# A change to a kernel

A Trainium2 kernel in raw Bass. Each change is traced through the code before it is run; then its result is given, and at the end why.

## The inputs

From the reference program:

~~~python
D_MODEL = 1024
BATCH = 1
SEQ = 1024
DEPTH = 1
DEC_BATCH = 1
DEC_SEQ = 32
PAST_LEN = 256
CHUNK = 64
N_META = 16
HEAD_DIM = 64
A_HEADS = 8
A_KV_HEADS = 2
A_GROUP = A_HEADS // A_KV_HEADS
A_WINDOW = 128
A_WIN_CHUNKS = A_WINDOW // CHUNK
B_HEADS = 8
SB_BLOCK = 128
ROPE_THETA = 10000.0
N_GROUPS = 4
EXPERTS_PER_GROUP = 8
N_EXPERTS = N_GROUPS * EXPERTS_PER_GROUP
TOP_K = 2
D_EXPERT = 512
MOE_BLOCK = 128
LN_EPS = 1e-5
NEG_INF = -1e30
ALPHA = (2 * DEPTH) ** 0.25
BETA_INIT = (8 * DEPTH) ** -0.25
A_Q = A_HEADS * HEAD_DIM
A_KV = A_KV_HEADS * HEAD_DIM
B_W = B_HEADS * HEAD_DIM
OFF_QA = 0
OFF_KA = OFF_QA + A_Q
OFF_VA = OFF_KA + A_KV
OFF_QB = OFF_VA + A_KV
OFF_KB = OFF_QB + B_W
OFF_VB = OFF_KB + B_W
OFF_GA = OFF_VB + B_W
OFF_GB = OFF_GA + D_MODEL
IN_W = OFF_GB + D_MODEL
kernel_name = 'hybrid_swa_sink_stickbreak_hmoe_stream'
~~~

The reference program's inputs, by name, type and shape:

~~~text
x_prompt: float32 [1, 1024, 1024]
x_sample: float32 [1, 32, 1024]
cache_a_k: float32 [1, 1, 128, 2, 64]
cache_a_v: float32 [1, 1, 128, 2, 64]
cache_b_k: float32 [1, 1, 256, 8, 64]
cache_b_v: float32 [1, 1, 256, 8, 64]
meta_tokens: float32 [16, 1024]
w_in: float32 [1, 1024, 4352]
attn_sinks: float32 [1, 8]
w_oa: float32 [1, 512, 1024]
w_ob: float32 [1, 512, 1024]
w_out: float32 [1, 1024, 1024]
ln1_g: float32 [1, 1024]
ln1_b: float32 [1, 1024]
w_router_group: float32 [1, 1024, 4]
b_router_group: float32 [1, 4]
w_router_expert: float32 [1, 1024, 32]
b_router_expert: float32 [1, 32]
w_gate: float32 [1, 32, 1024, 512]
w_up: float32 [1, 32, 1024, 512]
w_down: float32 [1, 32, 512, 1024]
ln2_g: float32 [1, 1024]
ln2_b: float32 [1, 1024]
~~~

## The kernel

This version passes the check below. Parts that the changes do not touch are left out, as marked.

~~~python
from contextlib import ExitStack
import concourse.bass as bass
from concourse import mybir
ALU = mybir.AluOpType
ACT = mybir.ActivationFunctionType
AX = mybir.AxisListType
F32 = mybir.dt.float32
F32R = mybir.dt.float32r
I32 = mybir.dt.int32
U32 = mybir.dt.uint32
P = 128
D = 1024
SEQ, DEC, META, PAST = 1024, 32, 16, 256
TOK = SEQ + DEC + META
LIVE = SEQ + DEC
# ... lines 16 to 20 left out
NT = SEQ // P
AWIN = 128
NE, NG, EPG = 32, 4, 8
DE = 512
MAXBLK = NE + 2 * LIVE // P
ALPHA = 2.0 ** 0.25
EPS = 1e-5
NEG = -1e30
# ... lines 29 to 68 left out
TURNS.append(("w", NUNIT))
TURN_OF_W = {n: k for k, (what, n) in enumerate(TURNS) if what == "w"}
# ... lines 71 to 80 stand in the diff
K_IDENT, K_NTRI, K_NONES, K_SUP, K_ONES, K_MASK, K_ROT = (P * n for n in range(7))
K_BAND = 7 * P
K_SMASK = K_BAND + BAND
K_IOTA = K_SMASK + NH * DEC
K_TOK = K_IOTA + MAXBLK + 1
K_HALF = K_TOK + NTL
K_N = K_HALF + 1
def rows_of(t):
    return P if t < NT else DEC
def build(nc, io):
    with ExitStack() as ctx:
# ... lines 92 to 98 stand in the diff
            def __init__(self, base):
                self.at = base
            def take(self, name, shape, dt=F32):
                n = 4
                for k in shape[1:]:
                    n *= k
                t = nc.alloc_sbuf_tensor_at(name, shape, dt, offset=self.at)
                self.at += (n + 31) // 32 * 32
                assert self.at <= limit, (name, self.at, limit)
                return t
# ... lines 109 to 112 left out
        ps = ctx.enter_context(nc.psum_tensor("ps", [P, 8, 512], F32))
        keep = Region((nc.sbuf_base + 31) // 32 * 32)
        const = keep.take("const", [P, K_N])
        ident, ntri, nones, sup, ones, blkmask, rot = (const[:, k:k + P] for k in range(0, 7 * P, P))
# ... lines 117 to 119 left out
        iota = const[:, K_IOTA:K_IOTA + MAXBLK + 1]
# ... lines 121 to 191 left out
        xn = [r.take(f"xn{n}", [P, D]) for n in range(2)]
# ... lines 193 to 201 stand in the diff
        g2 = r.take("g2", [P, D])
        b2 = r.take("b2", [P, D])
        wr = r.take("wr", [P, KD, NR])
# ... lines 205 to 234 stand in the diff
        e_raw, e_hi, e_lo = map(list, zip(*[r.split(f"we{n}", [P, GC]) for n in range(2)]))
        assert r.at <= nc_u
# ... lines 237 to 251 left out
        tick = nc.alloc_sbuf_tensor_at("tick", [1, 1], F32, offset=scratch_end + 32)
# ... lines 253 to 258 left out
        def s(name):
            if name not in sems:
                sems[name] = sem(name)
            return sems[name]
# ... lines 263 to 270 stand in the diff
            return t.bitcast(F32)
        @block.sync
        def _(sp):
            for k in range(KD):
                sp.dma_start(xraw[:, k, :], io["xT"][:, k, :]).then_inc(s(f"k_in{k}"), 16)
                if k < 2:
                    sp.dma_start(wraw[k][:], io["w_u"][CHUNKS[k]]).then_inc(s(f"w_in{k}"), 16)
            sp.dma_start(const[:], io["const"]).then_inc(s("const_in"), 16)
            sp.dma_start(cos[:], io["cos"]).then_inc(s("const_in"), 16)
            sp.dma_start(sin[:], io["sin"]).then_inc(s("const_in"), 16)
            sp.dma_start(sinks[:], io["sinks"].partition_broadcast(P)).then_inc(s("const_in"), 16)
# ... lines 282 to 317 left out
            for k in range(KD):
                sp.dma_start(oraw[:, k, :], io["w_out"][k]).then_inc(s(f"k_in{k}"), 16)
                if k == 0:
                    for n in range(2):
                        sp.dma_start(xn[n][:], io["x_nat"][P * n:P * n + P, :]).then_inc(s(f"xn_in{n}"), 16)
# ... lines 323 to 330 stand in the diff
                sp.dma_start(h_rows[P * t:P * t + M, :], hkeep[0:M, t, :]).then_inc(s("rows_out"), 16)
# ... lines 332 to 335 left out
            def load_piece(e, n, q):
                c = slice(2 * PIECE * q, 2 * PIECE * q + 2 * PIECE)
                src = io["w_moe"][bass.ds(e, 1), n, :, c].rearrange("a p c -> (a p) c")
                sp.dma_start(e_raw[n][:, c], src).then_inc(s(E_IN[n][q]), 16)
# ... lines 340 to 354 left out
            for t in range(NTL):
# ... lines 356 to 362 stand in the diff
        @block.tensor
        def _(pe):
# ... lines 365 to 465 left out
            def a_values(n):
# ... lines 467 to 470 left out
                for t in range(nb + 1):
                    for g in range(2):
# ... lines 473 to 477 left out
                        last = pe.matmul(ps[rows, OUT_A, 0:P], v, x, start=t == 0, stop=t == nb,
                                         skip_group_check=True)
# ... lines 480 to 549 left out
            def b_values(n):
# ... lines 551 to 559 left out
                for t in range(hi - lo + (lo == 0)):
                    for a in range(2):
# ... lines 562 to 564 left out
                        last = pe.matmul(ps[rows, 6 + tile % 2, 0:P],
                                         vall_m[:, p, rows] if meta else vn[p % 2][:, lo + t, rows],
                                         x[0:META, :] if meta else x, start=opens(n) and t == 0, stop=meta,
                                         skip_group_check=True)
# ... lines 569 to 599 left out
            def s_values():
# ... lines 601 to 603 left out
                for a in range(2):
                    rows = slice(HD * a, HD * a + HD)
                    for m in range(PAIRS):
                        h = 2 * m + a
                        o = ps[rows, 6 + a, DEC * m:DEC * m + DEC]
                        for k, v in enumerate((cv_b[:, 0, HD * h:HD * h + HD], cv_b[:, 1, HD * h:HD * h + HD],
                                               vall_m[:, m, rows], vall_s[:, m, rows])):
                            at = P * (4 * a + k) + DEC * m
# ... lines 612 to 672 left out
            def route_logits(t):
                M = rows_of(t)
# ... lines 675 to 691 stand in the diff
                pe.wait_ge(s("ms_split"), t + 1)
                if t >= 2:
                    pe.wait_ge(s("r_added"), t - 1)
# ... lines 695 to 700 stand in the diff
                        o, cols = ps[0:M, 2 * n + c, :], slice(512 * c, 512 * c + 512)
                        pe.matmul(o, ms_hi[n][:, k, 0:M], ohi[:, k, cols], start=k == 0, stop=False)
                        pe.matmul(o, ms_hi[n][:, k, 0:M], olo[:, k, cols], start=False, stop=False)
                        last = pe.matmul(o, ms_lo[n][:, k, 0:M], ohi[:, k, cols], start=False, stop=k == KD - 1)
# ... lines 705 to 722 stand in the diff
                    last = pe.transpose(ps[:, 2 + k // 4, P * (k % 4):P * (k % 4) + P], xg[:, P * k:P * k + P], ident)
                last.then_inc(s("xb_tr"), 1)
            def turn_h(b, half):
                pe.wait_ge(s("hid"), 2 * b + (half + 1))
# ... lines 727 to 729 left out
            def block_mm(b, e, first):
                for half in range(2):
                    if not first:
                        pe.wait_ge(s("hid"), 2 * (b - 1) + (half + 1))
                    for k in range(KD):
                        if half == 0 and k == 0:
                            pe.wait_ge(s("xb_split"), 2 * b + 2)
                        if half == 1 and k == 5:
# ... lines 738 to 744 stand in the diff
                        last = pe.matmul(o, xb_lo[:, k, :], e_hi[half][:, c], start=False, stop=k == KD - 1)
                        if k in (3, 7):
                            last.then_inc(s(f"w_used{half}"), 1)
# ... lines 748 to 750 left out
                for k in range(4):
                    if k == 1:
# ... lines 753 to 759 stand in the diff
                        pe.matmul(o, hb_hi[:, k, :], e_lo[2][:, cols], start=False, stop=False)
                        last = pe.matmul(o, hb_lo[:, k, :], e_hi[2][:, cols], start=False, stop=k == 3)
# ... lines 762 to 771 left out
        def _(act):
# ... lines 773 to 934 left out
            def normalise(n, M, x):
# ... lines 936 to 948 stand in the diff
            for k in range(KD):
                act.wait_ge(s(f"k_in{k}"), 32)
                act.activation(ohi[:, k, :], oraw[:, k, :], ACT.Copy).then_inc(s("o_hi"), 1)
            for t in range(NTL):
                if t + 1 < NTL:
                    ms_round(t + 1)
# ... lines 955 to 964 stand in the diff
                for c in range(2):
                    act.activation(yb[:, 512 * c:512 * c + 512], ps[:, 5 + c, :], ACT.Copy).then_inc(s("y_read"), 1)
                act.wait_ge(s("y_read"), 2 * done)
                act.dma_start(y_rows[bass.ds(P * (done - 1), P), :], yb[:]).then_inc(s("rows_out"), 16)
            def round_third(n, e, pieces=range(4)):
                for q in pieces:
# ... lines 971 to 977 stand in the diff
                               ).then_inc(s("silu"), 1)
            def round_x(b):
                act.wait_ge(s("xb_tr"), b + 1)
                for c in range(2):
                    act.activation(xb_hi[:, 4 * c:4 * c + 4, :], ps[:, 2 + c, :].rearrange("p (k m) -> p k m", k=4),
                                   ACT.Copy).then_inc(s("xb_hi"), 1)
            def round_h(half, b):
                act.wait_ge(s("hb_tr"), 2 * b + (half + 1))
# ... lines 986 to 988 left out
            def new_expert(b, e, first):
                if not first:
                    round_third(0, e)
                    drain_y(b)
                    round_third(1, e)
                silu(0, b)
                if not first:
                    round_third(2, e, range(2))
                round_h(0, b)
                if not first:
                    round_third(2, e, range(2, 4))
                silu(1, b)
                round_x(b + 1)
                round_h(1, b)
            def more_blocks(e, b):
                last = act.value_load(last_blk[0:1, bass.ds(e, 1)], min_val=0, max_val=MAXBLK - 1)
                with act.If(last > b):
                    with act.Fori(b + 1, last + 1) as more:
                        drain_y(more)
                        silu(0, more)
                        round_h(0, more)
# ... lines 1010 to 1017 stand in the diff
            act.wait_ge(s("plan"), 3)
            more_blocks(0, 0)
# ... lines 1020 to 1036 left out
        def _(dve):
            steps = [0]
            def link(ins):
                steps[0] += 1
                ins.then_inc(s("dve_step"), 1)
                dve.wait_ge(s("dve_step"), steps[0])
# ... lines 1043 to 1216 left out
                mix_of(2 * i + 1, 1, False)
# ... lines 1218 to 1226 stand in the diff
                dve.tensor_tensor(ms_lo[n][:, :, 0:M], mT[:, :, P * t:P * t + M], as_f32(ms_hi[n][:, :, 0:M]),
                                  ALU.subtract).then_inc(s("ms_split"), 1)
            def stats(n, M, x):
# ... lines 1230 to 1235 left out
                dve.tensor_scalar(v[:, 2:3], v[:, 1:2], EPS, None, ALU.add).then_inc(s("var_out"), 1)
                dve.tensor_scalar(v[:, 3:4], v[:, 0:1], -1.0, None, ALU.mult).then_inc(s("var_out"), 1)
            def norm1(t):
# ... lines 1239 to 1242 left out
                dve.scalar_tensor_tensor(out=halves(h), in0=halves(xn[n][0:M, :]), scalar=ALPHA,
                                         in1=ps[0:M, 2 * n:2 * n + 2, :], op0=ALU.mult, op1=ALU.add
# ... lines 1245 to 1297 stand in the diff
                dve.tensor_tensor(olo[:, k, :], oraw[:, k, :], as_f32(ohi[:, k, :]), ALU.subtract
                                  ).then_inc(s("o_split"), 1)
            for t in range(NTL):
# ... lines 1301 to 1324 stand in the diff
            link(dve.tensor_tensor(cells, total[0:1, :].rearrange("p (o e) -> p o e", o=1).to_broadcast([1, NB1, NE]),
                                   iota[0:1, :].rearrange("p (b o) -> p b o", o=1).to_broadcast([1, NB1, NE]),
# ... lines 1327 to 1334 left out
            link(dve.scalar_tensor_tensor(out=blk[:, 3, :], in0=blk[:, 0, :], scalar=float(NTL),
                                          in1=blk[:, 2, :], op0=ALU.mult, op1=ALU.add))
# ... lines 1337 to 1352 stand in the diff
                    dve.wait_ge(s("hb_tr"), 2 * (b - 1) + (half + 1))
                c = slice(HH * half, HH * half + HH)
# ... lines 1355 to 1368 left out
            def new_expert(b, e):
                rest_third(0, e)
                rest_third(1, e)
                hidden(0, b, False)
                rest_third(2, e, range(1))
                rest_h(0, b)
                rest_third(2, e, range(1, 2))
                hidden(1, b, False)
                rest_third(2, e, range(2, 4))
                rest_h(1, b)
                rest_x(b + 1)
            def more_blocks(e, b):
                last = dve.value_load(last_blk[0:1, bass.ds(e, 1)], min_val=0, max_val=MAXBLK - 1)
                with dve.If(last > b):
                    with dve.Fori(b + 1, last + 1) as more:
                        hidden(0, more, False)
                        rest_h(0, more)
# ... lines 1386 to 1400 stand in the diff
            link(dve.tensor_tensor(own, onehot[:].rearrange("p t k e -> p (t k) e"),
# ... lines 1402 to 1416 stand in the diff
                if t >= 2:
                    dve.wait_ge(s(f"y_out{n}"), 16 * (t // 2))
                dve.tensor_tensor(on[n][0:M, :], yg[t % YB][0][0:M, :], b2[0:M, :], ALU.add).then_inc(s("out_done"), 1)
# ... lines 1420 to 1432 left out
        def _(pool):
            pool.wait_ge(s("rope_done"), 3 * NROPE)
            pool.tensor_copy(qas_s[:], U[:, C_QA:C_QA + 4, SAM:MET]).then_inc(s("as_staged"), 1)
            for i in range(NT):
                pool.wait_ge(s("a_qhi"), i + 1)
                pool.tensor_tensor(qal[i % 2][:], U[:, C_QA:C_QA + 4, P * i:P * i + P], as_f32(qah[i % 2][:]),
                                   ALU.subtract).then_inc(s("a_qlo"), 1)
            pool.wait_ge(s("a_out"), NUA + 1)
            for dst, src in ((ident_r, ident), (mask_r, blkmask)):
# ... lines 1442 to 1451 stand in the diff
                pool.tensor_tensor(v[:, 4:5], v[:, 2:3], const[0:M, K_HALF:K_HALF + 1], ALU.pow
                                   ).then_inc(s("rstd"), 1)
                pool.wait_ge(s("rstd"), 2 * n + 1)
                pool.tensor_tensor(v[:, 5:6], v[:, 3:4], v[:, 4:5], ALU.mult).then_inc(s("rstd"), 1)
# ... lines 1456 to 1468 stand in the diff
                rstd(t, M)
# ... lines 1470 to 1481 stand in the diff
                pool.tensor_tensor(tick[:], zero[0:1, :], zero[0:1, :], ALU.add).then_inc(s("pool_step"), 1)
            def fetch(b, first):
# ... lines 1484 to 1492 left out
                pool.indirect_dma_start(out=xg[:], out_offset=None, in_=h_rows,
                                        in_offset=bass.IndirectOffsetOnAxis(ap=idx[:, 0:1], axis=0)
                                        ).then_inc(s("x_got"), 16)
            def more_blocks(e, b):
                last = pool.value_load(last_blk[0:1, bass.ds(e, 1)], min_val=0, max_val=MAXBLK - 1)
# ... lines 1498 to 1504 stand in the diff
            more_blocks(0, 0)
            with pool.Fori(1, NE) as e:
# ... lines 1507 to 1512 left out
            def collect(t):
# ... lines 1514 to 1516 left out
                for k in range(2):
                    pool.indirect_dma_start(
                        out=yg[n][k][0:M, :], out_offset=None, in_=y_rows,
                        in_offset=bass.IndirectOffsetOnAxis(ap=ydest[0:M, t, k:k + 1], axis=0)
# ... lines 1521 to 1530 left out
def constants(np):
# ... lines 1532 to 1546 left out
    const = np.concatenate([np.asarray(c, np.float32) for c in cols], axis=1)
# ... lines 1548 to 1552 left out
def lay_out(np, x):
    a = {k: np.asarray(v) for k, v in x.items()}
    const, cos, sin = constants(np)
# ... lines 1556 to 1574 left out
    d["x_nat"] = np.concatenate([a["x_prompt"][0], a["x_sample"][0]])
    for k in ("ln1_g", "ln1_b", "ln2_g", "ln2_b"):
# ... lines 1577 to 1582 stand in the diff
    moe[:, 0:2] = gu.transpose(1, 4, 3, 2, 0, 5).reshape(NE, 2, P, GC)
# ... lines 1584 to 1587 left out
def kernel(**inputs):
# ... lines 1589 to 1593 left out
    io = {k: nc.dram_tensor(k, v.shape, mybir.dt.from_np(v.dtype), kind="ExternalInput").ap()
          for k, v in arrays.items()}
    for k, shape in _OUTS.items():
        io[k] = nc.dram_tensor(k, shape, F32, kind="ExternalOutput").ap()
# ... lines 1598 to 1605 left out
    return tuple(np.ascontiguousarray(x) for x in out)
~~~

## The check

Each version is built for the chip and then run in the instruction-level simulator with its race detector on. The run must end, and the outputs must be finite and agree with the reference within bounds. A version can fail by a data race, a semaphore race, a deadlock, NaN or inf, wrong values, a read of memory that it has not written, or a refusal by the build. The simulator fills memory that was never written with NaN and refuses most reads of bytes that still belong to an earlier tile. The race detector takes semaphore waits and drains, with what follows from them, as order. Queue order serves between TensorE's matmuls and transposes, except in the row-tile case below; on another engine it does not order a compute instruction's write after an earlier compute instruction's read, whatever the distance. It also counts as data races, when nothing orders them, two engines on one PSUM bank and 32-partition quadrant, reads included; two matmuls from different row tiles of one tiling mode into one bank and quadrant; and two Pool instructions in which different Q7 cores both read or both write the same 16 partitions, the cores being counted from each operand's start partition. A wait on an engine's compute instruction covers its earlier compute instructions. Most reads of SBUF or PSUM bytes last written under another tensor's name are refused, padding included.

## Change 1, to the kernel above

~~~diff
--- before.py
+++ after.py
@@ -71,10 +71,12 @@
 TURN_OF_V = {p: k for k, (what, p) in enumerate(TURNS) if what == "v"}
 NTL = NT + 1
 NR = NG + NE
-VROWS = NTL * P
 GC = KD * DE
 SILU_SET = "silu_and_others"
-TABR = NE * NTL // 3
+NCOL = NE * NTL
+BATCH = [(0, 4), (4, 7), (7, NTL)]
+RING = 4
+PLACES = 64
 PIECE = GC // 4
 YB = 5
 HH = DE // 2
@@ -92,7 +94,6 @@
         def sem(name):
             return ctx.enter_context(nc.semaphore(name))
         limit = nc.sbuf_usable_end
-        tok_table = nc.dram_tensor("tok_table", [NE * VROWS, 1], I32, kind="Internal").ap()
         h_rows = nc.dram_tensor("h_rows", [LIVE, D], F32, kind="Internal").ap()
         y_rows = nc.dram_tensor("y_rows", [MAXBLK * P, D], F32, kind="Internal").ap()
         class Region:
@@ -193,9 +194,10 @@
         hT = r.take("hT", [P, KD, P])
         g1 = r.take("g1", [P, D])
         assert r.at <= work
-        tab_i = r.take("tab_i", [TABR, 3, P], I32)
-        tab_f = r.take("tab_f", [TABR, 3, P])
-        tokens = r.take("tokens", [P, NE * NTL], I32)
+        tokens = r.take("tokens", [P, NCOL], I32)
+        at_col = [r.take(f"at_col{n}", [P, NCOL]) for n in range(RING)]
+        count = r.take("count", [P, NCOL])
+        seen = [r.take(f"seen{n}", [P, NE]) for n in range(len(BATCH) + 1)]
         assert r.at <= work
         r = Region(after_m)
         b1 = r.take("b1", [P, D])
@@ -205,30 +207,35 @@
         rbias = r.take("rbias", [P, NR])
         bn = r.take("bn", [P, 2, 6])
         mv = [r.take(f"mv{n}", [P, 6]) for n in range(2)]
-        rt = r.take("rt", [P, 16 * 8])
-        el = r.take("el", [P, NG, EPG])
-        elm = r.take("elm", [P, NG, EPG])
-        gi = r.take("gi", [P, 8], U32)
-        ei = r.take("ei", [P, 8], U32)
+        lg = r.take("lg", [P, NTL, NR])
+        falling = r.take("falling", [P, EPG])
+        gtop, elow, etop, e2top, gsum, eden = (r.take(n, [P, NTL, 1]) for n in ("gtop", "elow", "etop", "e2top", "gsum",
+                                                                               "eden"))
+        gd, gm, gsel, gexp = (r.take(n, [P, NTL, NG]) for n in ("gd", "gm", "gsel", "gexp"))
+        elm = r.take("elm", [P, 4, NG, EPG])
+        ed, em, ed2 = (r.take(n, [P, 4, EPG]) for n in ("ed", "em", "ed2"))
+        eoh = r.take("eoh", [P, 4, 2, EPG])
+        erank = r.take("erank", [P, NTL, 2])
+        gap, second = (r.take(n, [P, NTL, 1]) for n in ("gap", "second"))
         onehot = r.take("onehot", [P, NTL, 2, NE])
-        chosen = r.take("chosen", [P, NE])
-        seen = r.take("seen", [P, NE])
-        posx = r.take("posx", [P, 2, NE])
+        chosen = r.take("chosen", [P, NTL, NE])
+        posx = r.take("posx", [P, 4, 2, NE])
         exk = r.take("exk", [P, NTL, 2])
         loc = r.take("loc", [P, NTL, 2])
         prow = r.take("prow", [P, NTL, 2])
-        vdest = r.take("vdest", [P, NTL, 2], I32)
-        tokid = r.take("tokid", [P, NTL], I32)
-        zeros_i = r.take("zeros_i", [P, NE * VROWS // P], I32)
+        tile_i = r.take("tile_i", [P, NTL, 2], I32)
+        tile_f = r.take("tile_f", [P, NTL, 2])
+        slot = r.take("slot", [P, NTL, 2])
+        colx = r.take("colx", [P, NTL, 2])
+        at_slot = [r.take(f"at_slot{n}", [P, P]) for n in range(RING)]
         cnt_i = r.take("cnt_i", [P, NE], I32)
         nblk = r.take("nblk", [P, NE])
-        cum = [r.take(f"cum{n}", [P, NE]) for n in range(2)]
+        cum = [r.take("cum", [P, NE])]
         first_row = r.take("first_row", [P, NE])
         blk = r.take("blk", [1, 4, MAXBLK + 1])
         blk_i = r.take("blk_i", [1, 2, MAXBLK + 1], I32)
         last_blk = r.take("last_blk", [1, NE], I32)
         yfirst = r.take("yfirst", [P, 2 * NTL])
-        ydest_done = r.take("ydest_done", [P, 1])
         ydest = r.take("ydest", [P, NTL, 2], I32)
         scratch_end = r.at
         r = Region(base)
@@ -263,8 +270,6 @@
         E_IN = [("g_in0", "w_in0"), ("g_in1", "w_in1"), ("g_in2", "g_in3")]
         E_IN_BEFORE = [(16 * KD, 16 * (NCH // 2)), (16 * KD, 16 * (NCH // 2)), (16 * KD, 0)]
         block = ctx.enter_context(nc.Block())
-        def col(M, n, a, b):
-            return rt[0:M, 8 * n + a:8 * n + b]
         def halves(t):
             return t.rearrange("p (a c) -> p a c", a=2)
         def as_f32(t):
@@ -323,8 +328,7 @@
                     for dst, src in ((g1, "ln1_g"), (b1, "ln1_b"), (g2, "ln2_g"), (b2, "ln2_b"), (rbias, "b_r")):
                         sp.dma_start(dst[:], io[src].partition_broadcast(P)).then_inc(s("ln_in"), 16)
                     sp.dma_start(wr[:], io["w_r"]).then_inc(s("ln_in"), 16)
-            sp.wait_ge(s("zeros"), 1)
-            sp.dma_start(tok_table.rearrange("(p c) o -> p (c o)", p=P), zeros_i[:]).then_inc(s("stored"), 16)
+                    sp.dma_start(count[:], io["count"].partition_broadcast(P)).then_inc(s("ln_in"), 16)
             for t in range(NTL):
                 M = rows_of(t)
                 sp.wait_ge(s("h_done"), t + 1)
@@ -356,7 +360,7 @@
                 M = rows_of(t)
                 sp.wait_ge(s("out_done"), t + 1)
                 sp.dma_start(io["y"][P * t:P * t + M, :], on[t % 2][0:M, :]).then_inc(s(f"y_out{t % 2}"), 16)
-            sp.wait_ge(s("stored"), 16 * 3)
+            sp.wait_ge(s("stored"), 16 * 2)
             sp.wait_ge(s("a_stored"), 16 * 2)
             sp.wait_ge(s("y_out0"), 16 * ((NTL + 1) // 2))
             sp.wait_ge(s("y_out1"), 16 * (NTL // 2))
@@ -675,17 +679,33 @@
                 pe.wait_ge(s("hT_out"), 2 * t + 2)
                 if t:
                     pe.wait_ge(s("r_read"), t)
+                done = sum(t > t1 for _, t1 in BATCH)
+                if done:
+                    pe.wait_ge(s("r_loc"), done)
                 for k in range(KD):
                     last = pe.matmul(ps[0:M, 6, 0:NR], hT[:, k, 0:M], wr[:, k, :], start=k == 0, stop=k == KD - 1)
                 last.then_inc(s("r_mm"), 1)
-            def route_places(t):
-                M = rows_of(t)
-                pe.wait_ge(s("r_chosen"), t + 1)
-                if t:
-                    pe.wait_ge(s("r_seen"), t)
-                pe.matmul(ps[0:M, 7, 0:NE], sup[0:M, 0:M], chosen[0:M, :], start=True, stop=False)
-                pe.matmul(ps[0:M, 7, 0:NE], ones[:, 0:M], seen[:], start=False, stop=True).then_inc(s("r_pos"), 1)
-            pe.wait_ge(s("ln_in"), 16 * 6)
+            def route_places(b):
+                t0, t1 = BATCH[b]
+                o = ps[:, 6, PLACES:PLACES + NE * (t1 - t0)]
+                pe.wait_ge(s("r_chosen"), b + 1)
+                later = [(chosen[:, t, :], t + 1) for t in range(t0, t1 - 1)]
+                if b:
+                    later.insert(0, (seen[b], t0))
+                last = pe.matmul(o, sup, chosen[:, t0:t1, :].rearrange("p t e -> p (t e)"), start=True,
+                                 stop=not later, skip_group_check=True)
+                for n, (x, t) in enumerate(later):
+                    last = pe.matmul(o[:, NE * (t - t0):].rearrange("p (t e) -> p t e", e=NE), ones,
+                                     x.rearrange("p (o e) -> p o e", o=1).to_broadcast([P, t1 - t, NE]), start=False,
+                                     stop=n == len(later) - 1, skip_group_check=True)
+                last.then_inc(s("r_pos"), 1)
+            def fill_tokens(n0, n1):
+                for n in range(n0, n1):
+                    M = rows_of(n // 2)
+                    pe.wait_ge(s("r_onehot"), n + 1)
+                    pe.matmul(ps[:, 7, 0:NCOL], at_slot[n % RING][0:M, :], at_col[n % RING][0:M, :], start=n == 0,
+                              stop=n == 2 * NTL - 1, skip_group_check=True).then_inc(s("r_filled"), 1)
+            pe.wait_ge(s("ln_in"), 16 * 7)
             pe.wait_ge(s("m_read"), 3 * KD + 2)
             for t in range(NTL):
                 M, n = rows_of(t), t % 2
@@ -695,6 +715,10 @@
                 for k in range(KD):
                     if t == 0:
                         pe.wait_ge(s("o_split"), k + 1)
+                    elif k == 3 and t in (6, 7):
+                        fill_tokens(4 * (t - 6), 4 * (t - 5))
+                    elif k == 4 and t in (5, 8):
+                        route_places((t - 5) // 3)
                     elif k == 7:
                         turn_rows(t - 1)
                     for c in range(2):
@@ -705,18 +729,13 @@
                 last.then_inc(s("o_mm"), 1)
                 if t:
                     route_logits(t - 1)
-                if t >= 2:
-                    route_places(t - 2)
+            fill_tokens(8, 12)
             turn_rows(NTL - 1)
+            fill_tokens(12, 14)
             route_logits(NTL - 1)
-            route_places(NTL - 2)
-            route_places(NTL - 1)
-            pe.wait_ge(s("r_seen"), NTL)
-            pe.matmul(ps[:, 0, 0:NE], ones, seen[:], start=True, stop=True).then_inc(s("r_count"), 1)
-            pe.wait_ge(s("tokens"), 1)
-            for g in range(3):
-                last = pe.transpose(ps[:, 1, TABR * g:TABR * g + TABR], tab_f[:, g, :], ident[0:TABR, 0:TABR])
-            last.then_inc(s("tab_tr"), 1)
+            route_places(2)
+            pe.matmul(ps[:, 0, 0:NE], ones, seen[3][:], start=True, stop=True).then_inc(s("r_count"), 1)
+            fill_tokens(14, 18)
             def turn_x(b):
                 pe.wait_ge(s("x_got"), 16 * b + 16)
                 for k in range(KD):
@@ -738,7 +757,7 @@
                             turn_h(b, 0)
                         if k % 2 == 0:
                             q = k // 2
-                            pe.wait_ge(s("e_split"), 12 * e + (4 * half + q + 1))
+                            pe.wait_ge(s("e_split"), 8 * e + (4 * half + q + 1))
                         o, c = ps[:, half, :], slice(2 * HH * k, 2 * HH * k + 2 * HH)
                         pe.matmul(o, xb_hi[:, k, :], e_hi[half][:, c], start=k == 0, stop=False)
                         pe.matmul(o, xb_hi[:, k, :], e_lo[half][:, c], start=False, stop=False)
@@ -753,7 +772,7 @@
                         turn_h(b, 1)
                     if k % 2 == 0:
                         pe.wait_ge(s("hb_split"), 2 * b + (k // 2 + 1))
-                    pe.wait_ge(s("e_split"), 12 * e + (8 + k + 1))
+                    pe.wait_ge(s("d_split"), 4 * e + (k + 1))
                     for c in range(2):
                         o, cols = ps[:, 5 + c, :], slice(D * k + 512 * c, D * k + 512 * c + 512)
                         pe.matmul(o, hb_hi[:, k, :], e_hi[2][:, cols], start=k == 0, stop=False)
@@ -936,13 +955,12 @@
                 act.wait_ge(s("rstd"), 2 * n + 2)
                 act.activation(x, x, ACT.Identity, bias=mv[n % 2][0:M, 5:6], scale=mv[n % 2][0:M, 4:5]
                                ).then_inc(s("normed"), 1)
-            def route_exp(t):
-                M = rows_of(t)
-                act.wait_ge(s("r_nmax"), t + 1)
-                act.activation(col(M, 4, 0, 4), col(M, 0, 0, 4), ACT.Exp, bias=col(M, 3, 0, 1),
-                               accum_out=col(M, 5, 0, 1)).then_inc(s("r_exp"), 1)
-                act.wait_ge(s("r_gap"), t + 1)
-                act.activation(col(M, 7, 0, 1), col(M, 6, 0, 1), ACT.Exp).then_inc(s("r_exp"), 1)
+            def route_exp(b):
+                t0, t1 = BATCH[b]
+                act.wait_ge(s("r_less"), b + 1)
+                act.activation(gexp[:, t0:t1, :], gd[:, t0:t1, :], ACT.Exp).then_inc(s("r_exp"), 1)
+                act.wait_ge(s("r_gap"), b + 1)
+                act.activation(second[:, t0:t1, :], gap[:, t0:t1, :], ACT.Exp).then_inc(s("r_exp"), 1)
             act.wait_ge(s("m_out"), 3 * KD + 1)
             act.preload_act_table_set("exp_and_others")
             ms_round(0)
@@ -955,10 +973,9 @@
                 if t:
                     hT_drain(t - 1)
                 normalise(t, rows_of(t), hkeep[0:rows_of(t), t, :])
-                if t:
-                    route_exp(t - 1)
+                if t in (5, 8):
+                    route_exp((t - 5) // 3)
             hT_drain(NTL - 1)
-            route_exp(NTL - 1)
             def drain_y(done):
                 act.wait_ge(s("w_used2"), KD + 2 * done)
                 act.wait_ge(s("rows_out"), 16 * (NTL - 1) + 16 * done)
@@ -971,7 +988,7 @@
                     if q % 2 == 0:
                         act.wait_ge(s(E_IN[n][q // 2]), E_IN_BEFORE[n][q // 2] + 16 * e + 16)
                     c = slice(PIECE * q, PIECE * q + PIECE)
-                    act.activation(e_hi[n][:, c], e_raw[n][:, c], ACT.Copy).then_inc(s("e_hi"), 1)
+                    act.activation(e_hi[n][:, c], e_raw[n][:, c], ACT.Copy).then_inc(s("d_hi" if n == 2 else "e_hi"), 1)
             def silu(half, b):
                 act.wait_ge(s(f"w_used{half}"), KD + 2 + 2 * b)
                 act.activation(sg[:, HH * half:HH * half + HH], ps[:, half, 0:HH], ACT.Silu
@@ -1010,8 +1027,9 @@
                         silu(1, more)
                         round_x(more + 1)
                         round_h(1, more)
-            for n in range(3):
+            for n in (2, 0, 1):
                 round_third(n, 0)
+            route_exp(2)
             act.preload_act_table_set(SILU_SET)
             round_x(0)
             new_expert(0, 0, True)
@@ -1218,9 +1236,7 @@
             mix_of(KD - 2, 0, False)
             mix_of(KD - 1, 1, True)
             dve.wait_ge(s("m_out"), 3 * KD + 1)
-            link(dve.memset(rt[:], -3e38))
-            link(dve.memset(seen[:], 0.0))
-            link(dve.memset(onehot[:], 0.0))
+            link(dve.memset(lg[:], 0.0))
             def ms_rest(t):
                 M, n = rows_of(t), t % 2
                 dve.wait_ge(s("ms_hi"), t + 1)
@@ -1245,53 +1261,102 @@
                                          ).then_inc(s("r_added"), 1)
                 dve.wait_ge(s("r_added"), t + 1)
                 stats(t, M, h)
-            def route(t):
+            def take_logits(t):
                 M = rows_of(t)
                 dve.wait_ge(s("r_mm"), t + 1)
-                link(dve.tensor_tensor(col(M, 0, 0, NG), ps[0:M, 6, 0:NG], rbias[0:M, 0:NG], ALU.add))
-                dve.tensor_tensor(el[0:M].rearrange("p g e -> p (g e)"), ps[0:M, 6, NG:NR], rbias[0:M, NG:NR],
-                                  ALU.add).then_inc(s("r_read"), 1)
-                link(dve.max(col(M, 1, 0, 8), col(M, 0, 0, 8)))
-                link(dve.max_index(gi[0:M, :], col(M, 1, 0, 8), col(M, 0, 0, 8)))
-                dve.tensor_scalar(col(M, 3, 0, 1), col(M, 1, 0, 1), -1.0, None, ALU.mult).then_inc(s("r_nmax"), 1)
-                link(dve.tensor_copy(col(M, 2, 0, 1), gi[0:M, 0:1]))
-                link(dve.tensor_scalar(col(M, 8, 0, NG), iota[0:M, 0:NG], col(M, 2, 0, 1), None, ALU.is_equal))
-                dve.wait_ge(s("r_read"), t + 1)
-                link(dve.tensor_tensor(elm[0:M], el[0:M],
-                                       col(M, 8, 0, NG).rearrange("p (g o) -> p g o", o=1).to_broadcast([M, NG, EPG]),
+                dve.tensor_tensor(lg[0:M, t, :], ps[0:M, 6, 0:NR], rbias[0:M, :], ALU.add).then_inc(s("r_read"), 1)
+            def spread(x, shape):
+                return x.to_broadcast(shape)
+            def first_top(out, m, diff, n, T):
+                order = falling[:, EPG - n:EPG].rearrange("p (o c) -> p o c", o=1).to_broadcast([P, T, n])
+                link(dve.scalar_tensor_tensor(out=m, in0=diff, scalar=0.0, in1=order, op0=ALU.is_equal, op1=ALU.mult))
+                link(dve.tensor_reduce(out, m, AX.X, ALU.max))
+                return order
+            def route(b):
+                t0, t1 = BATCH[b]
+                T, t = t1 - t0, slice(t0, t1)
+                dve.wait_ge(s("r_read"), t1)
+                link(dve.tensor_reduce(gtop[:, t, :], lg[:, t, 0:NG], AX.X, ALU.max))
+                dve.tensor_tensor(gd[:, t, :], lg[:, t, 0:NG], gtop[:, t, :].to_broadcast([P, T, NG]), ALU.subtract
+                                  ).then_inc(s("r_less"), 1)
+                dve.wait_ge(s("r_less"), b + 1)
+                order = first_top(gtop[:, t, :], gm[:, t, :], gd[:, t, :], NG, T)
+                link(dve.tensor_tensor(gsel[:, t, :], order, gtop[:, t, :].to_broadcast([P, T, NG]), ALU.is_equal))
+                if t1 == NTL:
+                    for p in (DEC, 2 * DEC):
+                        last = dve.memset(gsel[p:2 * p, NT, :], 0.0)
+                    link(last)
+                mine = gsel[:, t, :].rearrange("p t (g o) -> p t g o", o=1).to_broadcast([P, T, NG, EPG])
+                link(dve.tensor_tensor(elm[:, 0:T], lg[:, t, NG:NR].rearrange("p t (g e) -> p t g e", g=NG), mine,
                                        ALU.mult))
-                link(dve.tensor_reduce(col(M, 9, 0, EPG), elm[0:M].rearrange("p g e -> p e g"), AX.X, ALU.add))
-                link(dve.max(col(M, 10, 0, 8), col(M, 9, 0, 8)))
-                link(dve.max_index(ei[0:M, :], col(M, 10, 0, 8), col(M, 9, 0, 8)))
-                dve.tensor_tensor(col(M, 6, 0, 1), col(M, 10, 1, 2), col(M, 10, 0, 1), ALU.subtract
-                                  ).then_inc(s("r_gap"), 1)
-                link(dve.tensor_copy(col(M, 11, 0, 2), ei[0:M, 0:2]))
-                link(dve.tensor_scalar(col(M, 12, 0, 1), col(M, 2, 0, 1), float(EPG), None, ALU.mult))
-                link(dve.tensor_scalar(exk[0:M, t, :], col(M, 11, 0, 2), col(M, 12, 0, 1), None, ALU.add))
+                link(dve.tensor_reduce(ed[:, 0:T, :], elm[:, 0:T].rearrange("p t g e -> p t e g"), AX.X, ALU.add))
+                link(dve.tensor_reduce(etop[:, t, :], ed[:, 0:T, :], AX.X, ALU.max))
+                link(dve.tensor_tensor(ed[:, 0:T, :], ed[:, 0:T, :], etop[:, t, :].to_broadcast([P, T, EPG]),
+                                       ALU.subtract))
+                order = first_top(erank[:, t, 0:1], em[:, 0:T, :], ed[:, 0:T, :], EPG, T)
+                link(dve.tensor_tensor(eoh[:, 0:T, 0, :], order, erank[:, t, 0:1].to_broadcast([P, T, EPG]),
+                                       ALU.is_equal))
+                link(dve.scalar_tensor_tensor(out=ed2[:, 0:T, :], in0=eoh[:, 0:T, 0, :], scalar=NEG,
+                                              in1=ed[:, 0:T, :], op0=ALU.mult, op1=ALU.add))
+                dve.tensor_reduce(gap[:, t, :], ed2[:, 0:T, :], AX.X, ALU.max).then_inc(s("r_gap"), 1)
+                dve.wait_ge(s("r_gap"), b + 1)
+                link(dve.tensor_tensor(ed2[:, 0:T, :], ed2[:, 0:T, :], gap[:, t, :].to_broadcast([P, T, EPG]),
+                                       ALU.subtract))
+                order = first_top(erank[:, t, 1:2], em[:, 0:T, :], ed2[:, 0:T, :], EPG, T)
+                link(dve.tensor_tensor(eoh[:, 0:T, 1, :], order, erank[:, t, 1:2].to_broadcast([P, T, EPG]),
+                                       ALU.is_equal))
                 for k in range(2):
-                    link(dve.tensor_scalar(onehot[0:M, t, k, :], iota[0:M, 0:NE], exk[0:M, t, k:k + 1], None,
-                                           ALU.is_equal))
-                if t:
-                    place(t - 1)
-                dve.tensor_tensor(chosen[0:M, :], onehot[0:M, t, 0, :], onehot[0:M, t, 1, :], ALU.add
-                                  ).then_inc(s("r_chosen"), 1)
-                dve.wait_ge(s("r_exp"), 2 * t + 2)
-                link(dve.tensor_scalar(col(M, 13, 0, 1), col(M, 7, 0, 1), 1.0, None, ALU.add))
-                link(dve.tensor_tensor(col(M, 13, 1, 2), col(M, 13, 0, 1), col(M, 5, 0, 1), ALU.mult))
-                link(dve.reciprocal(prow[0:M, t, 0:1], col(M, 13, 1, 2)))
-                link(dve.tensor_tensor(prow[0:M, t, 1:2], prow[0:M, t, 0:1], col(M, 7, 0, 1), ALU.mult))
-            def place(t):
-                M = rows_of(t)
-                dve.wait_ge(s("r_chosen"), t + 1)
-                dve.wait_ge(s("r_pos"), t + 1)
-                link(dve.tensor_tensor(posx[0:M], onehot[0:M, t],
-                                       ps[0:M, 7, 0:NE].rearrange("p (o e) -> p o e", o=1).to_broadcast([M, 2, NE]),
-                                       ALU.mult))
-                link(dve.tensor_reduce(loc[0:M, t, :], posx[0:M], AX.X, ALU.add))
-                dve.scalar_tensor_tensor(out=vdest[0:M, t, :], in0=exk[0:M, t, :], scalar=float(VROWS),
-                                         in1=loc[0:M, t, :], op0=ALU.mult, op1=ALU.add).then_inc(s("r_dest"), 1)
-                dve.tensor_tensor(seen[0:M, :], seen[0:M, :], chosen[0:M, :], ALU.add).then_inc(s("r_seen"), 1)
-                dve.wait_ge(s("r_seen"), t + 1)
+                    link(dve.tensor_tensor(
+                        onehot[:, t, k, :].rearrange("p t (g e) -> p t g e", g=NG), mine,
+                        eoh[:, 0:T, k, :].rearrange("p t (o e) -> p t o e", o=1).to_broadcast([P, T, NG, EPG]), ALU.mult))
+                dve.tensor_tensor(chosen[:, t, :], onehot[:, t, 0, :], onehot[:, t, 1, :], ALU.add
+                                  ).then_inc(s("r_all"), 1)
+                dve.wait_ge(s("r_all"), b + 1)
+                if b:
+                    link(dve.tensor_reduce(seen[b + 1][:], chosen[:, t, :].rearrange("p t e -> p e t"), AX.X, ALU.add))
+                    dve.tensor_tensor(seen[b + 1][:], seen[b + 1][:], seen[b][:], ALU.add).then_inc(s("r_chosen"), 1)
+                else:
+                    dve.tensor_reduce(seen[1][:], chosen[:, t, :].rearrange("p t e -> p e t"), AX.X, ALU.add
+                                      ).then_inc(s("r_chosen"), 1)
+                link(dve.tensor_scalar(elow[:, t, :], gtop[:, t, :], -float(EPG), float(EPG * (NG + 1)), ALU.mult,
+                                       ALU.add))
+                link(dve.tensor_tensor(exk[:, t, :], elow[:, t, :].to_broadcast([P, T, 2]), erank[:, t, :],
+                                       ALU.subtract))
+            def place(b):
+                t0, t1 = BATCH[b]
+                T, t = t1 - t0, slice(t0, t1)
+                at = ps[:, 6, PLACES:PLACES + NE * T].rearrange("p (t o e) -> p t o e", t=T, o=1)
+                dve.wait_ge(s("r_pos"), b + 1)
+                dve.tensor_tensor(posx[:, 0:T], onehot[:, t], at.to_broadcast([P, T, 2, NE]), ALU.mult
+                                  ).then_inc(s("r_loc"), 1)
+                dve.wait_ge(s("r_loc"), b + 1)
+                link(dve.tensor_reduce(loc[:, t, :], posx[:, 0:T], AX.X, ALU.add))
+                link(dve.tensor_copy(tile_i[:, t, :], loc[:, t, :]))
+                link(dve.tensor_scalar(tile_i[:, t, :], tile_i[:, t, :], 7, None, ALU.arith_shift_right))
+                link(dve.tensor_copy(tile_f[:, t, :], tile_i[:, t, :]))
+                link(dve.scalar_tensor_tensor(out=slot[:, t, :], in0=tile_f[:, t, :], scalar=-float(P), in1=loc[:, t, :],
+                                              op0=ALU.mult, op1=ALU.add))
+                link(dve.scalar_tensor_tensor(out=colx[:, t, :], in0=exk[:, t, :], scalar=float(NTL),
+                                              in1=tile_f[:, t, :], op0=ALU.mult, op1=ALU.add))
+            def mark(n0, n1):
+                for n in range(n0, n1):
+                    t, k, M = n // 2, n % 2, rows_of(n // 2)
+                    if n >= RING:
+                        dve.wait_ge(s("r_filled"), n - RING + 1)
+                    dve.tensor_scalar(at_slot[n % RING][0:M, :], count[0:M, 0:P], slot[0:M, t, k:k + 1], None,
+                                      ALU.is_equal)
+                    dve.tensor_scalar(at_col[n % RING][0:M, :], count[0:M, :], colx[0:M, t, k:k + 1],
+                                      const[0:M, K_TOK + t:K_TOK + t + 1], ALU.is_equal, ALU.mult
+                                      ).then_inc(s("r_onehot"), 1)
+            def weights(b):
+                t0, t1 = BATCH[b]
+                t = slice(t0, t1)
+                dve.wait_ge(s("r_exp"), 2 * b + 2)
+                link(dve.tensor_reduce(gsum[:, t, :], gexp[:, t, :], AX.X, ALU.add))
+                link(dve.scalar_tensor_tensor(out=eden[:, t, :], in0=second[:, t, :], scalar=1.0, in1=gsum[:, t, :],
+                                              op0=ALU.add, op1=ALU.mult))
+                link(dve.reciprocal(prow[:, t, 0:1], eden[:, t, :]))
+                link(dve.tensor_tensor(prow[:, t, 1:2], prow[:, t, 0:1], second[:, t, :], ALU.mult))
             ms_rest(0)
             for k in range(KD):
                 dve.wait_ge(s("o_hi"), k + 1)
@@ -1301,24 +1366,35 @@
                 if t + 1 < NTL:
                     ms_rest(t + 1)
                 if t == 0:
-                    dve.wait_ge(s("ln_in"), 16 * 6)
+                    dve.wait_ge(s("ln_in"), 16 * 7)
+                    for k in range(EPG):
+                        last = dve.memset(falling[:, k:k + 1], float(EPG - k))
+                    link(last)
+                if t in (5, 8):
+                    place((t - 5) // 3)
                 norm1(t)
                 if t:
-                    route(t - 1)
-            route(NTL - 1)
-            place(NTL - 1)
+                    take_logits(t - 1)
+                if t in (4, 7):
+                    route((t - 4) // 3)
+                if t in (5, 8):
+                    mark(*((0, 4) if t == 5 else (8, 14)))
+                    weights((t - 5) // 3)
+                if t == 6:
+                    mark(4, 8)
+            take_logits(NTL - 1)
+            route(2)
+            place(2)
+            mark(14, 18)
             dve.wait_ge(s("r_count"), 1)
             link(dve.tensor_scalar(cnt_i[:], ps[:, 0, 0:NE], float(P - 1), None, ALU.add))
             link(dve.tensor_scalar(cnt_i[:], cnt_i[:], 7, None, ALU.arith_shift_right))
             link(dve.tensor_copy(nblk[:], cnt_i[:]))
             link(dve.tensor_scalar(nblk[:], nblk[:], 1.0, None, ALU.max))
-            link(dve.tensor_copy(cum[0][:], nblk[:]))
-            a, d = 0, 1
-            while d < NE:
-                link(dve.tensor_tensor(cum[1 - a][:, d:], cum[a][:, d:], cum[a][:, :NE - d], ALU.add))
-                link(dve.tensor_copy(cum[1 - a][:, :d], cum[a][:, :d]))
-                a, d = 1 - a, 2 * d
-            total = cum[a]
+            total = cum[0]
+            link(dve.tensor_tensor_scan(total[:], ones[:, 0:NE], nblk[:], 0.0, ALU.mult, ALU.add))
+            dve.wait_ge(s("r_filled"), 2 * NTL)
+            dve.tensor_copy(tokens[:], ps[:, 7, 0:NCOL]).then_inc(s("tokens"), 1)
             dve.tensor_scalar(last_blk[:], total[0:1, :], -1.0, None, ALU.add).then_inc(s("plan"), 1)
             NB1 = MAXBLK + 1
             cells = cmp[0:1, 0:NB1 * NE].rearrange("p (b e) -> p b e", e=NE)
@@ -1337,16 +1413,15 @@
             dve.tensor_copy(blk_i[:, 0, :], blk[:, 0, :]).then_inc(s("plan"), 1)
             dve.tensor_scalar(blk_i[:, 1, :], blk[:, 3, :], float(NE * NTL - 1), None, ALU.min
                               ).then_inc(s("plan"), 1)
-            dve.wait_ge(s("tab_in"), 16)
-            dve.tensor_copy(tab_f[:], tab_i[:]).then_inc(s("tokens"), 1)
-            dve.wait_ge(s("tab_tr"), 1)
-            dve.tensor_copy(tokens[:], ps[:, 1, 0:NE * NTL]).then_inc(s("tokens"), 1)
             def rest_third(n, e, pieces=range(4)):
                 for q in pieces:
-                    dve.wait_ge(s("e_hi"), 12 * e + (4 * n + q + 1))
+                    if n == 2:
+                        dve.wait_ge(s("d_hi"), 4 * e + (q + 1))
+                    else:
+                        dve.wait_ge(s("e_hi"), 8 * e + (4 * n + q + 1))
                     c = slice(PIECE * q, PIECE * q + PIECE)
                     dve.tensor_tensor(e_lo[n][:, c], e_raw[n][:, c], as_f32(e_hi[n][:, c]), ALU.subtract
-                                      ).then_inc(s("e_split"), 1)
+                                      ).then_inc(s("d_split" if n == 2 else "e_split"), 1)
             def hidden(half, b, first):
                 dve.wait_ge(s("silu"), 2 * b + (half + 1))
                 if not first:
@@ -1386,15 +1461,21 @@
                         hidden(1, more, False)
                         rest_x(more + 1)
                         rest_h(1, more)
+            rest_third(2, 0)
             rest_third(0, 0)
             rest_third(1, 0)
             rest_x(0)
-            rest_third(2, 0)
             hidden(0, 0, True)
             rest_h(0, 0)
             hidden(1, 0, True)
             rest_x(1)
             rest_h(1, 0)
+            weights(2)
+            more_blocks(0, 0)
+            with dve.Fori(1, NE) as e:
+                b = dve.value_load(last_blk[0:1, bass.ds(e - 1, 1)], min_val=0, max_val=MAXBLK - 2) + 1
+                new_expert(b, e)
+                more_blocks(e, b)
             link(dve.tensor_tensor(first_row[:], total[:], nblk[:], ALU.subtract))
             link(dve.tensor_scalar(first_row[:], first_row[:], float(P), None, ALU.mult))
             own = cmp[:, 0:NTL * 2 * NE].rearrange("p (a e) -> p a e", e=NE)
@@ -1402,15 +1483,8 @@
                                    first_row[:].rearrange("p (o e) -> p o e", o=1).to_broadcast([P, 2 * NTL, NE]),
                                    ALU.mult))
             link(dve.tensor_reduce(yfirst[:], own, AX.X, ALU.add))
-            for t in range(NTL):
-                M = rows_of(t)
-                link(dve.tensor_tensor(ydest[0:M, t, :], yfirst[0:M, 2 * t:2 * t + 2], loc[0:M, t, :], ALU.add))
-            dve.tensor_copy(ydest_done[:], total[:, 0:1]).then_inc(s("ydest"), 1)
-            more_blocks(0, 0)
-            with dve.Fori(1, NE) as e:
-                b = dve.value_load(last_blk[0:1, bass.ds(e - 1, 1)], min_val=0, max_val=MAXBLK - 2) + 1
-                new_expert(b, e)
-                more_blocks(e, b)
+            dve.tensor_tensor(ydest[:].rearrange("p t k -> p (t k)"), yfirst[:], loc[:].rearrange("p t k -> p (t k)"),
+                              ALU.add).then_inc(s("ydest"), 1)
             def shift2(t):
                 M, n = rows_of(t), t % 2
                 dve.wait_ge(s("gained"), NTL + t + 1)
@@ -1442,10 +1516,7 @@
                 last = pool.tensor_copy(dst[:], src)
             last.then_inc(s("b_vstaged"), 1)
             pool.wait_ge(s("w_used2"), KD)
-            pool.memset(zeros_i[:], 0).then_inc(s("zeros"), 1)
-            pool.tensor_copy(tokid[:], const[:, K_TOK:K_TOK + NTL]).then_inc(s("pool_step"), 1)
-            pool.wait_ge(s("pool_step"), 1)
-            pool.wait_ge(s("stored"), 16 * 3)
+            pool.memset(tick[:], 0.0).then_inc(s("pool_step"), 1)
             def rstd(n, M):
                 v = mv[n % 2][0:M]
                 pool.wait_ge(s("var_out"), 2 * n + 2)
@@ -1456,13 +1527,6 @@
             def gain(n, x, g):
                 pool.wait_ge(s("normed"), n + 1)
                 pool.tensor_tensor(x, x, g, ALU.mult).then_inc(s("gained"), 1)
-            def enter(t):
-                M = rows_of(t)
-                pool.wait_ge(s("r_dest"), t + 1)
-                for k in range(2):
-                    pool.indirect_dma_start(
-                        out=tok_table, out_offset=bass.IndirectOffsetOnAxis(ap=vdest[0:M, t, k:k + 1], axis=0),
-                        in_=tokid[0:M, t:t + 1], in_offset=None).then_inc(s("table_in"), 16)
             for t in range(NTL):
                 M = rows_of(t)
                 h = hkeep[0:M, t, :]
@@ -1470,12 +1534,6 @@
                 gain(t, h, g1[0:M, :])
                 pool.wait_ge(s("gained"), t + 1)
                 pool.tensor_tensor(h, h, b1[0:M, :], ALU.add).then_inc(s("h_done"), 1)
-                if t >= 2:
-                    enter(t - 2)
-            enter(NTL - 2)
-            enter(NTL - 1)
-            pool.wait_ge(s("table_in"), 16 * 2 * NTL)
-            pool.dma_start(tab_i[:], tok_table.rearrange("(g r p) o -> r g (p o)", g=3, p=P)).then_inc(s("tab_in"), 16)
             pool.wait_ge(s("rows_out"), 16 * NTL)
             def step(count):
                 pool.wait_ge(s("pool_step"), count)
@@ -1498,7 +1556,7 @@
                 with pool.If(last > b):
                     with pool.Fori(b + 1, last + 1) as more:
                         fetch(more + 1, False)
-            pool.wait_ge(s("tokens"), 2)
+            pool.wait_ge(s("tokens"), 1)
             fetch(0, True)
             pool.wait_ge(s("plan"), 3)
             fetch(1, False)
@@ -1577,6 +1635,7 @@
         d[k] = a[k][0]
     d["w_r"] = np.concatenate([a["w_router_group"][0], a["w_router_expert"][0]], axis=1
                               ).reshape(KD, P, NR).transpose(1, 0, 2)
+    d["count"] = np.arange(NCOL, dtype=np.float32)
     d["b_r"] = np.concatenate([a["b_router_group"][0], a["b_router_expert"][0]])
     gu = np.stack([a["w_gate"][0], a["w_up"][0]]).reshape(2, NE, KD, P, 2, HH)
     moe = np.empty((NE, 3, P, GC), np.float32)
~~~

### Trace

1. Hunks in order.
- Constants: `VROWS`, `TABR` go; `NCOL` = 32·9 = 288, `BATCH` = (0,4),(4,7),(7,9), `RING` = 4, `PLACES` = 64 come in.
- DRAM: `tok_table` goes. SBUF: `tab_i`, `tab_f` go; `at_col`, `count`, `seen`, `lg`, `at_slot` and batched routing tiles come in.
- `col` goes. SP: the zero store goes, a `count` load joins `ln_in` (7·16); final `stored` is 32.
- PE: logits stay in bank 6 columns 0:36, places move to bank 6 columns 64 up, and tokens accumulate in bank 7 columns 0:288; new `r_loc`, `r_onehot`, `r_filled`.
- PE expert part: `e_split` at 8 per expert, `d_split` at 4.
- ACT: `route_exp` per batch; third 2 rounded first, on `d_hi`.
- DVE: `take_logits`, `route`, `place`, `mark`, `weights`; scan for `total`; `ydest` moved after the expert loop.
- Pool: table scatter goes; `tick` memset; `tokens` wait is 1. Host: `count`.

2. Does the removed Pool and SP work leave a waiter? `stored` loses one increment and its final wait drops from 48 to 32; the Pool wait on 48 is gone. `pool_step` still receives its first 1, now from `pool.memset(tick[:], 0.0)`. `tokens` now has one producer, `dve.tensor_copy(tokens[:], ps[:, 7, 0:NCOL])`, and waits on 1. Counts agree.

3. Ring trips. `mark(0, 4)` at DVE t=5 has n<4 and needs no wait. `mark(4, 8)` at t=6 waits `r_filled` 1..4, from PE `fill_tokens(0, 4)` at t=6, k=3, which needs `r_onehot` 1..4 only. `mark(8, 14)` at t=8 waits 5..10: 5..8 come at PE t=7, and 9, 10 from `fill_tokens(8, 12)` after the loop. That fill needs `r_onehot` 9..12, which the DVE gives before n=13 waits. Before it the PE runs `route_logits(7)`, which needs `r_read` 7 (DVE t=7) and `hT_out` 16. `mark(14, 18)` ends on `r_filled` 14, given by `fill_tokens(12, 14)`. No cycle, and slot reuse is always behind the matmul that read the slot.

4. Bank 7: `start=n == 0` on 128 output rows, all later ones accumulate; the copy waits `r_filled` 18. 288 fp32 fit a bank. Tile 8 uses K=32 from partition 0. Who else uses bank 7 in this phase is partly in lines left out; the former places used it there.

5. ACT order: `route_exp(0)` at t=5 waits `r_less` 1 and `r_gap` 1, both from DVE t=4; `weights(0)` comes after `norm1(5)`, so `normalise(5)` is not held. `route_exp(2)` needs `r_gap` 3 and `weights(2)` comes after the first block. Both close.

6. Values. First maximum: `falling` is 8..1; for groups `falling[:, 4:8]` is 4..1, rank = 4−index, and `elow` = −8·rank+40 = 8·index+8; minus `erank` = 8−e gives 8·index+e. Right. Padding rows of tile 8: `lg` is zeroed, and `gsel` is cleared on 32:64 and 64:128, so `onehot` and `chosen` are 0 there. `seen[3]` is the total. The scan computes 1·state+nblk, a running sum.
   Places: `sup` gives earlier rows of a tile; `ones` times `chosen[t]` goes to tiles t+1 on, and `seen[b]` to all the batch. The broadcasts add zero steps only in later dims, on moving operands. Right.

7. Expert counters: thirds 0 and 1 give 8 `e_hi`/`e_split` per expert, third 2 gives 4 `d_hi`/`d_split`, and PE waits `8 * e + (4 * half + q + 1)` and `4 * e + (k + 1)`. Consistent with ACT's and DVE's new first order 2, 0, 1.

8. Bank 6 is now shared by logits and places. Write of places against the earlier read of logits: PE `route_places(0)` at t=5, k=4 waits `r_chosen` 1, which follows `dve.wait_ge(s("r_read"), t1)` = 4. Logits 0..3 are read by then. Ordered.

9. The other direction: the next writer of bank 6 after `route_places(0)` is `route_logits(4)` at the end of PE t=5. Is the DVE read of the places finished? That read is the `posx` product in `place(0)`, which increments `r_loc`. The guard is
   `done = sum(t > t1 for _, t1 in BATCH)`.
   For t=4: 4>4 is false, so `done` = 0 and no wait on `r_loc` is issued. For t=5 it is 1.

10. Does another wait order it? `route_logits(4)` waits `hT_out` 10 and `r_read` 4. `r_read` 4 is `take_logits(3)`, in DVE t=4, before `place(0)`, which stands in DVE t=5 after `ms_rest(6)`. `hT_out` 10 comes from ACT `hT_drain(4)`, fed by PE `turn_rows(4)`, in turn by the Pool's `h_done` for tile 4 and so by `norm1(4)`, DVE t=4. PE t=5 itself waits `ms_split` 6, which is `ms_rest(5)`, run in DVE t=4, and `r_added` 4, which is `norm1(3)`. The bodies of `turn_rows`, `hT_drain` and `ms_round` are left out, but they are unchanged while `r_loc` is new; a DVE signal after `place(0)` would have to be from t=5's `norm1(5)` or later, and nothing for tile 4 depends on that.

11. The order found at t=5 is redundant: `route_logits(5)` waits `r_read` 5, from `take_logits(4)`, which already follows `place(0)`. So the `r_loc` wait never covers the case that needs it. The same gap recurs at batch 1: `route_places(1)` runs at PE t=8, then `route_logits(7)` has 7>4 true and 7>7 false, so it waits `r_loc` 1, while the read in `place(1)` is the second. `r_read` 7 is from DVE t=7, before `place(1)` in t=8.

12. Do disjoint columns excuse it? Logits use columns 0:36, places 64:192, all 128 partitions, so the same bank and quadrants. By the Trainium skill's page on PSUM, a TensorE write and a VectorE read of one bank and quadrant at once is a collision whatever the columns. The check counts this pair too.

13. Remaining places: `ydest` is written over all rows before its increment, `loc` and `yfirst` being linked; `cmp` is reused after `plan` work on the same engine through `link`. `mark`'s two pointer scalars are both fp32. The early `count` load lands in the region that also holds `g1`, loaded alongside; the waits ahead of it are left out. The SBUF total cannot be formed.

14. Weighing: no deadlock, count or value fault was found. The unordered pair on bank 6, the DVE `posx` read of `place(0)` against the PE logits of tile 4, has no chain on any schedule, and repeats for tile 7. The forecast is a data race.

Verdict before the run: it fails with a data race (chance of passing: 8 in 100).

### Result

The version failed with a data race.

~~~text
PsumBankConflict: PSUM bank conflict (core 0): PE WRITE(ps) and the earlier DVE READ(ps) both use PSUM bank 6, partitions 0-31, and nothing orders them: the earlier instruction is DVE instruction #832 and engine PE is only synchronized with DVE instructions through #828.
Prior Instruction I-8893 : DVE TensorTensor wait:S[r_pos]>=1 out=[dt.float32@posx_180_set:[[256, 128], [1, 256]]] in=[dt.float32@onehot_178_set:[[576, 128], [1, 256]], dt.float32@ps_set+3136:[[4096, 128], [32, 4], [0, 2], [1, 32]]] op=AluOpType.mult  update:S[r_loc]++1
Current Instruction I-5038 :  PE Matmult wait:S[r_read]>=4 out=[dt.float32@ps_set+3072:[[4096, 128], [1, 36]]] in=[dt.float32@wr_153_set:[[288, 128], [1, 36]], dt.float32@hT_138_set:[[1024, 128], [1, 128]]] start_tensor_calc=True stop_tensor_calc=False tile_size=(128, 128) tile_position=(0, 0) 
~~~

## Why change 1 failed

Another version passed the same check. Against the failing version:

~~~diff
--- before.py
+++ after.py
@@ -679,7 +679,7 @@
                 pe.wait_ge(s("hT_out"), 2 * t + 2)
                 if t:
                     pe.wait_ge(s("r_read"), t)
-                done = sum(t > t1 for _, t1 in BATCH)
+                done = sum(t >= t1 for _, t1 in BATCH)
                 if done:
                     pe.wait_ge(s("r_loc"), done)
                 for k in range(KD):
~~~

The cause is `done = sum(t > t1 for _, t1 in BATCH)`. PE at t=5 runs `route_places(0)`, which writes bank 6 columns 64:192, and then `route_logits(4)`, which writes columns 0:36 of the same bank (`ps_set+3136` and `ps_set+3072` in the message). The DVE product in `place(0)` reads the places and raises `r_loc`. For t=4, 4>4 is false, so `done` is 0 and no `r_loc` wait is issued. The matmul's own wait, `S[r_read]>=4`, comes from `take_logits(3)`, and the later `r_chosen` 1, which PE awaited in `route_places(0)`, comes from `route(0)`; both stand before `place(0)`. PE knows DVE only through #828, while the read is #832.

The deciding rule is the check's: two engines on one PSUM bank and quadrant need an order, reads included. The Trainium skill's PSUM page states the hazard, even for disjoint columns.

The repair's `t >= t1` gives 1 at t=4 and 2 at t=7, so PE waits for the reads of `place(0)` and `place(1)`. It is a real cure, because `r_loc` is raised by the reading instruction itself.

A chip would be exposed too: that page measures a TensorE write against a VectorE read as `PSUM_COLLISION`, with wrong data for the reader. Later matmuls separate the two in time, but nothing bounds how late DVE may be; not run on a chip.

The trace in hindsight. The forecast was right. Steps 9 and 10 decided it: no `r_loc` wait at t=4, and `r_read` 4 only reaching `take_logits(3)`. The message confirms both, with `S[r_read]>=4` on the matmul. 

Step 10 rested partly on the left-out bodies of `turn_rows`, `hT_drain` and `ms_round`; "only synchronized with DVE instructions through #828" settles that. The doubts of step 4 (other users of bank 7) and step 13 (the waits ahead of the `count` load, the SBUF total) rested on left-out lines and are settled for the check by the passing version, which keeps those lines. The repeat at tile 7 in step 11 was not run in the failing version; the passing version's `t >= t1` removes it by waiting `r_loc` 2.

To carry over. When a change puts two results in one PSUM bank, name for each TensorE write the last read by another engine and evaluate the guarding count at the batch boundary itself, here t equal to `t1`; disjoint columns do not excuse the pair.
